# A change to a kernel

A Trainium2 kernel in Tile. Each change is traced through the code before it is run; then its result is given, and at the end why.

## The inputs

From the reference program:

~~~python
D_MODEL = 1024
BATCH = 1
SEQ = 512
DEPTH = 2
N_A = DEPTH // 2
N_B = DEPTH - N_A
N_HEADS = 16
HEAD_DIM = D_MODEL // N_HEADS
CONV_W = 31
FFN_DIM = 2816
FFN_CONV_W = 3
PLE_DIM = 256
Q_BLOCK = 128
LN_EPS = 1e-5
DN_ALPHA = (2.0 * DEPTH) ** 0.25
DN_BETA = (8.0 * DEPTH) ** -0.25
DEPTH_2 = 1
HEAD_DIM_2 = 64
ROPE_DIM = HEAD_DIM_2 // 4
ROPE_THETA = 500000.0
DIFF_HEADS = 4
DIFF_V_DIM = 2 * HEAD_DIM_2
NSA_HEADS = 8
NSA_KV_HEADS = 2
NSA_GROUP = NSA_HEADS // NSA_KV_HEADS
N_BRANCH = 3
CMP_BLOCK = 32
CMP_STRIDE = 16
CMP_HIDDEN = 4 * HEAD_DIM_2
SEL_BLOCK = 64
SEL_TOP_N = 16
WINDOW = 512
D_FF = 2816
SEL_Q_CHUNK = 64
MIX_WIDTH = DIFF_HEADS * DIFF_V_DIM + NSA_HEADS * HEAD_DIM_2
IN_SIZES = (DIFF_HEADS * 2 * HEAD_DIM_2, DIFF_HEADS * 2 * HEAD_DIM_2, DIFF_HEADS * DIFF_V_DIM,
            NSA_HEADS * HEAD_DIM_2) + (NSA_KV_HEADS * HEAD_DIM_2,) * 6 + (NSA_HEADS * N_BRANCH,)
IN_WIDTH = sum(IN_SIZES)
EPS = 1e-6
NEG_INF = -1e30
FORCE_SCORE = 1e9
def setup_inputs(seed=0):
    out = dict(first_inputs(seed))
    for name, value in second_inputs(seed + 1).items():
        if name != "x":
            out[name + "_2"] = value
    return out
def setup_inputs(seed=0):
    import zlib
    import numpy as np
    out = dict(_drawn_inputs(seed))
    spreads = {}
    factors = {'a_pw1_b': 4.302,
     'a_ln_g': 4.801,
     'a_ln_b': 4.452,
     'ffn_conv_b': 6.452,
     'lambda_k2_2': 40.875,
     'cmp_pe_k_2': 25.554,
     'a_pw2_b': 3.458}
    for name, (base, spread) in spreads.items():
        noise = np.random.default_rng([zlib.crc32(name.encode()), seed]).standard_normal(out[name].shape)
        drawn = base * np.exp(spread * noise) if base else spread * noise
        out[name] = jnp.asarray(drawn.astype(out[name].dtype))
    for name, factor in factors.items():
        out[name] = (out[name] * factor).astype(out[name].dtype)
    return out
~~~

## The kernel

This version passes the check below. Parts that the changes do not touch are left out, as marked.

~~~python
import math
from contextlib import ExitStack, contextmanager
import numpy as np
import concourse.bass as bass
import concourse.tile as tile
from concourse import mybir
from concourse.masks import make_identity
from concourse._compat import with_exitstack
F32 = mybir.dt.float32
F32R = mybir.dt.float32r
BF16 = mybir.dt.bfloat16
AF = mybir.ActivationFunctionType
OP = mybir.AluOpType
AX = mybir.AxisListType
P = 128
S = 512
D = 1024
F = 2816
ND = D // P
WCOLS = 4 * 264
NW = 4
# ... lines 22 to 29 stand in the diff
CPRIO = 50
KROWS = {"wv0": ((0, 4), (4, 8)), "wv1": ((0, 4), (4, 8)), "wvs": ((0, 3), (3, 6), (6, 8))}
SCALE = 0.125
ON_POOL = (0, 1, 2)
NF = F // P
CONV_W = 31
# ... lines 36 to 38 left out
A = (0, 256)
B = (256, 512)
# ... lines 41 to 57 left out
def body(ctx: ExitStack, tc: tile.TileContext, ins, outs, stop=99):
# ... lines 59 to 63 left out
    resp = ctx.enter_context(tc.tile_pool(name="res", bufs=1))
    tmp = ctx.enter_context(tc.tile_pool(name="tmp", bufs=2))
# ... lines 66 to 69 left out
    Pools.aux, Pools.mm = (ctx.enter_context(tc.tile_pool(name=f"ps_{t}", bufs=2, space=PSUM)) for t in ("aux", "mm"))
    @contextmanager
    def banks(**kinds):
        with ExitStack() as es:
            for t, n in kinds.items():
                setattr(Pools, t, es.enter_context(tc.tile_pool(name=f"ps_{t}", bufs=n, space=PSUM, reuse_waits="tile")))
# ... lines 76 to 85 left out
    def more_weights(n):
        with tc.tile_pool(name="wx", bufs=n, reuse_waits="tile") as Pools.more:
# ... lines 88 to 91 left out
    def dense():
        Pools.mturn = 0
        with banks(mx=4), tc.tile_pool(name="nrm", bufs=2, reuse_waits="tile") as Pools.nrm:
            yield
    def sbuf(name):
        return tc.tile_pool(name=name, bufs=1, reuse_waits="tile")
# ... lines 98 to 103 left out
    def wstage(src, nk=8, gain=None):
        w = wst.tile([P, WCOLS], F32, name="w", tag="w")
        n = nk * src.shape[-1]
        nc.sync.dma_start(w[:, :n].rearrange("p (k b) -> p k b", k=nk), src)
        if gain is not None:
            b = src.shape[-1]
            nc.gpsimd.tensor_mul(w[:, :n].rearrange("p (k b) -> p k b", k=nk), w[:, :n].rearrange("p (k b) -> p k b", k=nk),
                                 gain.unsqueeze(2).to_broadcast([P, nk, b]))
        return w[:, :n]
    def wsplit(w, nk=8, eng=None, place=None):
        n = w.shape[-1]
        if place:
            h, l = place
        else:
            pool = wsp if Pools.turn % (NW + Pools.extra) < NW else Pools.more
            Pools.turn += 1
            h = pool.tile([P, WCOLS], F32R, name="wh", tag="wh")
            l = pool.tile([P, WCOLS], F32R, name="wl", tag="wl")
        nc.scalar.activation(h[:, :n], w, AF.Copy)
        (eng or nc.vector).tensor_sub(l[:, :n], w, h[:, :n])
        return tuple(t[:, :n].rearrange("p (k b) -> p k b", k=nk) for t in (h, l))
    def wload(src, nk=8, eng=None):
        w = wstage(src, nk)
        with tc.high_priority(offset=WPRIO):
            return wsplit(w, nk, eng)
    def gemm(acc, w, xs, c=FULL, k0=0, start=True, stop=True):
# ... lines 130 to 140 left out
    def split(dst, src, c=FULL, eng=None):
# ... lines 142 to 174 left out
    class LayerNorm:
# ... lines 176 to 180 left out
        def add(self, m):
            y = self.ys[m][:, self.s]
            if self.n == 0:
                with tc.high_priority(offset=PRIO):
                    self.shift(y)
            nc.vector.tensor_sub(y, y, self.cs)
            self.more(m, y)
# ... lines 188 to 208 left out
        def finish(self):
# ... lines 210 to 213 left out
            mq = tmp.tile([P, 4], F32, name="mq", tag="mq")
# ... lines 215 to 226 left out
            self.bc = tmp.tile([P, 2, 256], F32, name="bc", tag="bc")
# ... lines 228 to 233 left out
    class RMSNorm:
# ... lines 235 to 238 left out
        def add(self, m):
            y = self.ys[m][:, self.s]
            if self.n == 0:
                nc.scalar.activation(self.s2, y, AF.Square)
            else:
                sq = Pools.nrm.tile([P, 256], F32, name="sq", tag="sq")
                nc.scalar.activation(sq, y, AF.Square)
                self.eng.tensor_add(self.s2, self.s2, sq)
            self.n += 1
# ... lines 248 to 254 left out
        st = tmp.tile([P, 4], F32, name="st", tag="st")
# ... lines 256 to 268 left out
    def rms_to_res(rn, g, after):
        bc = tmp.tile([P, 256], F32, name="rb", tag="bc")
# ... lines 271 to 278 left out
    class Rows:
        bc, by = None, None
# ... lines 281 to 290 left out
            Rows.bc = resp.tile([P, S], F32, name="rows", tag="rows")
# ... lines 292 to 299 left out
        with tc.high_priority(offset=LATE if rn.c is B else 0):
# ... lines 301 to 312 left out
        with tc.high_priority(offset=LATE2 if ln.c is B else 0):
            Rows.by[ln.c] = nx.finish(Rows.bc[:, ln.s])
    def tail(src, xs, evac, norm, after, nk=8, lag=8):
# ... lines 316 to 342 left out
    def conformer():
# ... lines 344 to 347 left out
        with more_weights(1), sbuf("conv") as cp, sbuf("convy") as yp_:
# ... lines 349 to 375 left out
            def conv_pe_parts(m):
# ... lines 377 to 387 left out
                for k0 in range(0, CONV_W, 4):
                    nk = min(4, CONV_W - k0)
                    ds.append([cp.tile([P, 4, P], F32R, name=t, tag=t, bufs=8) for t in ("dh", "dl")])
                    for dst, src in zip(ds[-1], (whr.bitcast(F32), wlo)):
                        nc.gpsimd.affine_select(
                            out=dst[:, :nk], in_=src[:, k0:k0 + nk].unsqueeze(2).to_broadcast([P, nk, P]),
                            pattern=[[0, nk], [-1, P]], compare_op=OP.is_equal, fill=0.0,
# ... lines 395 to 443 left out
    def conformer_out():
        def evac(m, ps, c):
            c = slice(*c)
            nc.vector.tensor_add(res[m][:, c], res[m][:, c], ps[:, c])
        tail(lambda m: ins["pw2"][m], xs, evac, lambda c: LayerNorm(res, c),
             lambda ln: ln_to_x(ln, "mix_g0", "mix_b0"))
    def ffn(i, after):
        with ExitStack() as es:
            fp = es.enter_context(sbuf("ffn"))
# ... lines 453 to 477 left out
            def up(f, c=FULL, st=None):
                st = {} if st is None else st
                if not st:
                    st["w"] = wload(ins["gate"][i, f]), wload(ins["up"][i, f])
                    st["last"] = fp.tile([P, 2], F32, name="last", tag="last", bufs=HEAD) if c is A else None
                    hs[f] = (fp.tile([P, S], F32R, name="hh", tag="hh", bufs=10),
                             fp.tile([P, S], F32R, name="hl", tag="hl", bufs=10))
# ... lines 485 to 500 left out
            def evac(m, ps, c):
                c = slice(*c)
                nc.vector.tensor_add(res[m][:, c], res[m][:, c], ps[:, c])
# ... lines 504 to 517 left out
    def sticks():
        with more_weights(2), sbuf("att") as ap:
# ... lines 520 to 553 left out
            def values(m, jjs=(0, 1), st=None):
                st = {} if st is None else st
                if not st:
                    st["w"] = [wload(ins["wv"][m // 2, h], 4) for h in range(2)]
                    vv[m] = vv[m + 1] = ap.tile([P, 4, 2, 256], F32R, name="vst", tag="vst", bufs=2)
                for jj in jjs:
                    pv = mmps("pv")
                    for j2 in range(2):
                        j = 2 * jj + j2
                        js = slice(j * P, (j + 1) * P)
                        o = pv[:, j2 * 256:(j2 + 1) * 256]
                        for k in range(ND):
                            wh, wl = (t[:, k % 4, :] for t in st["w"][k // 4])
                            xh, xl = xs[k]
                            nc.tensor.matmul(o, xh[:, js], wh, start=k == 0, stop=False)
                            nc.tensor.matmul(o, xh[:, js], wl, start=False, stop=False)
                            nc.tensor.matmul(o, xl[:, js], wh, start=False, stop=k == ND - 1)
                    src = pv.rearrange("p (j a b d) -> p j a b d", j=2, a=2, b=2)
                    dst = vv[m][:, 2 * jj:2 * jj + 2]
                    for b, h0, l0 in ((0, 0, 64), (1, 192, 128)):
                        hi, lo = dst[:, :, :, h0:h0 + 64], dst[:, :, :, l0:l0 + 64]
                        nc.scalar.activation(hi, src[:, :, :, b], AF.Copy)
                        nc.vector.tensor_sub(lo, src[:, :, :, b], hi)
                return st
# ... lines 578 to 581 left out
            def head(m, b):
                rows = slice(64 * b, 64 * b + 64)
                (qh, ql), (kh, kl) = ((h[rows], l[rows]) for h, l in qk[m])
                zs, Ls = [], {}
                for u, n in zip(UNITS, WIDTH):
                    z = bank("mm" if m >= ZM and UNITS.index(u) in ZN else "z", "z")
                    for j, at, q0 in u:
                        js = slice(j * P, (j + 1) * P)
# ... lines 590 to 606 left out
                pav = auxps("pav")
                nmm = 0
                for u, n, z in zip(UNITS, WIDTH, zs):
                    for j, at, q0 in u:
                        for j2 in range(3, j - 1, -1):
                            lh, ll, at2, q2 = Ls[j2]
# ... lines 613 to 637 left out
            for m in range(ND):
# ... lines 639 to 641 left out
                if m + 2 < ND:
                    project(m + 2)
                    if m % 2 == 0:
                        values(m + 2)
            for m in range(ND):
                x = tmp.tile([P, S], F32, name="x", tag="ct")
                nc.vector.tensor_add(x, xs[m][0], xs[m][1])
                split(xs[m], os_[m])
                nc.scalar.activation(res[m], x, AF.Copy, scale=ALPHA)
    def sticks_out(after):
        def evac(m, ps, c):
            c = slice(*c)
            nc.vector.tensor_add(res[m][:, c], res[m][:, c], ps[:, c])
# ... lines 655 to 662 stand in the diff
                s = slice(*c)
                if not st:
                    st["w"] = wload(ins[f"{n}_gate"][f]), wload(ins[f"{n}_up"][f])
                    hs[f] = (fp.tile([P, S], F32R, name="hh", tag="hh", bufs=9),
                             fp.tile([P, S], F32R, name="hl", tag="hl", bufs=9))
# ... lines 668 to 670 left out
                ct = tmp.tile([P, S], F32, name="ct", tag="ct")[:, :c[1] - c[0]]
# ... lines 672 to 682 left out
            for k0, k1 in ((0, 6), (6, 14)):
# ... lines 684 to 686 left out
                for m in range(ND):
                    po = mmps("po")
                    gemm(po, wload(ins[f"{n}_down"][m][:, k0:k1], k1 - k0), [hs[k] for k in range(k0, k1)])
                    if k0 == 0:
                        nc.scalar.activation(acc[m], po, AF.Copy)
                    else:
                        nc.vector.tensor_add(acc[m], acc[m], po)
            while f < NF:
                up(f)
                f += 1
            def evac(m, ps, c):
                c = slice(*c)
                nc.vector.tensor_add(acc[m][:, c], acc[m][:, c], ps[:, c])
# ... lines 700 to 716 stand in the diff
            nc.vector.tensor_copy(cmask, cmaskf)
            identb = lp.tile([P, P], BF16, name="identb")
            nc.vector.tensor_copy(identb, ident)
            negf = tmp.tile([P, P], F32, name="negf", tag="bc")
            nc.gpsimd.memset(negf, 0.0)
            nc.gpsimd.affine_select(out=negf, in_=negf, pattern=[[-1, P]], compare_op=OP.is_ge, fill=-1e30,
                                    base=0, channel_multiplier=1)
            negb = lp.tile([P, P], BF16, name="negb")
# ... lines 725 to 740 left out
            gates = mp.tile([P, 4, 24], F32, name="gates")
# ... lines 742 to 749 left out
            class Stream:
                waiting = []
                done = set()
                @staticmethod
                def later(gen, n=1):
                    Stream.waiting.append([n, gen])
                @staticmethod
                def tick(flush=False):
                    for item in list(Stream.waiting):
                        item[0] -= 1
                        if item[0] <= 0 or flush:
                            try:
# ... lines 762 to 785 stand in the diff
                specs.append((src, nk, gain, place))
# ... lines 787 to 795 stand in the diff
                n = c[1] - c[0]
                r = mp.tile([P, S], F32, name="r", tag="r", bufs=RB)[:, :n]
                u = swapped[rotate_steps.turn % SW][:, :n]
                rotate_steps.turn += 1
                nc.scalar.activation(r, ps[:, s], AF.Copy)
                for h in range(0, P, 64):
                    nc.scalar.dma_start(u[h:h + 8], r[h + 8:h + 16])
# ... lines 803 to 812 stand in the diff
                else:
                    nc.vector.scalar_tensor_tensor(dst[1][:, s], t, sc, dst[0][:, s], op0=OP.mult, op1=OP.subtract)
                Stream.done.add(name)
            rotate_steps.turn = 0
            def feat(b, dst, name=None, sc=1.0, cs=(A, B), kind="mm", evac=None):
                w = use(b)
                ps = bank(kind, "pf")
                for c in cs:
                    for k in (0, 4):
                        gemm(ps, w, xs[k:k + 4], c, k, start=k == 0, stop=k == 4)
                        yield 1.31
                c = (cs[0][0], cs[-1][1])
                Stream.later(evac(ps) if evac else rotate_steps(ps, dst, c, sc, name))
            def rows(bs, evac, js=range(4), g0=None, kind="mm", name=None):
                ws = [tuple(t[:, k] for t in w) for w in map(use, bs) for k in range(w[0].shape[1])]
                n = ws[0][0].shape[-1]
                def out(j, pv, last):
                    r = Rows.by[A if j < 2 else B][:, j % 2:j % 2 + 1]
                    if g0 is not None:
                        nc.scalar.activation(gates[:, j, g0:g0 + n - 256], pv[:, 256:n], AF.Copy, scale=r)
                    evac(j, pv, r)
                    if last:
                        Stream.done.add(name)
                    return
                    yield
                for j in js:
                    pv = bank(kind, "pv")
                    t = slice(j * P, (j + 1) * P)
                    o = pv[:, :n]
                    for k in range(ND):
                        wh, wl = ws[k]
                        xh, xl = xs[k]
                        nc.tensor.matmul(o, xh[:, t], wh, start=k == 0, stop=False)
                        nc.tensor.matmul(o, xh[:, t], wl, start=False, stop=False)
                        nc.tensor.matmul(o, xl[:, t], wh, start=False, stop=k == ND - 1)
                        if k % 4 == 3:
                            yield 1.31
                    Stream.later(out(j, pv, j == js[-1]))
# ... lines 851 to 857 left out
            class Softmax:
# ... lines 859 to 861 left out
                def unit(self, u, n):
# ... lines 863 to 868 left out
                    for i, at in u:
                        w = max((i + 1) * P, 256)
                        qs = slice(i * P, (i + 1) * P)
# ... lines 872 to 887 left out
                def units(self):
                    return [lambda u=u, n=n: self.unit(u, n) for u, n in zip(QUNITS, QWIDTH)]
# ... lines 890 to 893 left out
                def scale(self):
# ... lines 895 to 901 left out
            class Turned:
                turn = 0
# ... lines 904 to 907 left out
                def turn_unit(self, u, n):
                    zt = bank("zt", "zt")
# ... lines 910 to 918 left out
                    else:
                        ah, al = (lp2.tile([P, S], F32R, name=a, tag=a, bufs=AH) for a in ("ah", "al"))
                        w = slice(0, n)
                    nc.scalar.activation(ah[:, w], zt[:, w], AF.Copy)
                    nc.vector.tensor_sub(al[:, w], zt[:, w], ah[:, w])
                    self.out[u] = (ah, al)
                def times_values(self, u):
                    ah, al = self.out[u]
                    for j, at, q0 in u:
                        self.products(j, q0, ah[:, at:at + S - q0], al[:, at:at + S - q0])
                def steps(self):
# ... lines 930 to 939 stand in the diff
                def evac(j, pv, r):
# ... lines 941 to 960 stand in the diff
                    nc.gpsimd.memset(xp[:, :, 256:264], 0.0)
                    xr = tmp.tile([P, S], F32, name="xr", tag="ct")
                    nc.vector.tensor_mul(xr, ps, Rows.bc)
                    yield 1
                    for g in range(2):
                        src = xr[64 * g:64 * g + 64].rearrange("p (n two) -> p two n", two=2)
                        for par in range(2):
# ... lines 968 to 974 stand in the diff
                hls = {}
                def offset(k0):
                    st = tmp.tile([P, 4, 64], F32, name="st", tag="sg")
                    hl = lp2.tile([P, 4, 2, 64], F32R, name="sthl", tag="sthl", bufs=1)
                    for k in range(4):
                        nc.vector.tensor_scalar(st[:, k].rearrange("p (g c) -> p g c", g=2),
                                                xp[:, :, k0 + k:k0 + k + 249:8], pe[:, i, k0 + k:k0 + k + 1], None, op0=OP.add)
                    nc.scalar.activation(hl[:, :, 0], st, AF.Copy)
# ... lines 983 to 985 left out
                for k0 in range(0, 16, 4):
# ... lines 987 to 989 left out
                    for k in range(4):
                        lhs = hls[k0][:, k].rearrange("p a b -> p (a b)")
                        nc.tensor.matmul(ph[:, :256], lhs, wh[:, k], start=k0 + k == 0, stop=False)
                        nc.tensor.matmul(ph[:, :256], lhs, wl[:, k], start=False, stop=k0 + k == 15)
                    yield 0.87
                def rest():
                    hid = tmp.tile([P, 256], F32, name="hid", tag="ct")
                    nc.scalar.activation(hid, ph[:, :256], AF.Copy)
                    yield 1
                    pf = auxps("pf")
                    for f in range(2):
# ... lines 1001 to 1009 stand in the diff
                            nc.tensor.matmul(po[:, :64], w2[:, f], ge[:, f], start=f == 0, stop=f == 1)
# ... lines 1011 to 1017 stand in the diff
                                                 po[64 * g:64 * g + 64, 32 * g:32 * g + 32], AF.Copy)
                        nc.scalar.activation(kcd[0], kf, AF.Copy)
                        nc.vector.tensor_sub(kcd[1], kf, kcd[0])
                    else:
                        for g in range(2):
                            rw = slice(32 * g, 32 * g + 32)
                            h0 = 64 * g
                            nc.scalar.activation(vcd[rw, g, h0:h0 + 64], po[rw, :64], AF.Copy)
                            nc.vector.tensor_sub(vcd[rw, g, 64 - h0:128 - h0], po[rw, :64], vcd[rw, g, h0:h0 + 64])
# ... lines 1027 to 1029 left out
            def compressed(q, t, out):
# ... lines 1031 to 1047 left out
                nc.vector.tensor_mul(sc, sc, cmask[:, 1].unsqueeze(2).to_broadcast([P, 4, 2, 32]))
                sm = tmp.tile([P, 8], F32, name="csm", tag="csm")
                nc.vector.tensor_reduce(sm, flat, axis=AX.X, op=OP.add)
                nc.vector.tensor_scalar_max(sm, sm, 0.5)
                nc.vector.reciprocal(sm, sm)
                nc.vector.tensor_mul(sm.rearrange("p (i g) -> p i g", g=2), sm.rearrange("p (i g) -> p i g", g=2),
                                     gates[:, :, t:t + 5:4])
                nc.vector.tensor_mul(flat, flat, sm.unsqueeze(2).to_broadcast([P, 8, 32]))
                yield 1
# ... lines 1057 to 1067 stand in the diff
                    r1 = p1.factors()
                    nc.vector.tensor_scalar_mul(r1, r1, nlam)
                    p1.scale()
                    for u, a, b in zip(QUNITS, p0.parts, p1.parts):
                        for i, at in u:
                            s = slice(at, at + (i + 1) * P)
                            nc.vector.scalar_tensor_tensor(a[:, s], a[:, s], r0[:, i:i + 1], b[:, s],
# ... lines 1075 to 1081 stand in the diff
                        for w, a in ((vh, ah), (vh, al), (vl, ah)):
                            nc.tensor.matmul(pav[:, q0:], w[:, j, hs], a, start=n[0] == 0, stop=n[0] == 11,
                                             skip_group_check=True)
                            n[0] += 1
                    def norm():
                        o = os_[h]
                        nc.scalar.activation(o, pav, AF.Copy)
                        sq = tmp.tile([P, S], F32, name="osq", tag="ct")
                        nc.scalar.activation(sq, o, AF.Square)
                        yield 1
                        rs = rms_sums(sq, 4, 0)
                        yield 2
                        bc = tmp.tile([P, S], F32, name="obc", tag="bc")
                        rms_spread(rs, 4, bc)
                        yield 1
                        nc.vector.tensor_mul(o, o, bc)
# ... lines 1098 to 1106 stand in the diff
                    p.scale()
# ... lines 1108 to 1118 stand in the diff
                        if br == 1:
                            return
                        while not st["pc"]:
                            Stream.tick()
                        nc.tensor.matmul(pav, vcd[:, g], st["pc"][0], start=False, stop=True, skip_group_check=True)
                        def out():
                            rw, orow = slice(64 * g, 64 * g + 64), slice(64 - 64 * g, 128 - 64 * g)
                            other = tmp.tile([P, S], F32, name="other", tag="bc")
                            nc.scalar.activation(other[rw], pav[orow], AF.Copy)
                            nc.vector.tensor_add(os_[4 + t][rw], pav[rw], other[rw])
                            Stream.done.add(f"n{t}{g}")
                            return
# ... lines 1131 to 1252 stand in the diff
                x = tmp.tile([P, S], F32, name="x", tag="ct")
                (nc.vector if m == 7 else nc.gpsimd).tensor_add(x, xs[m][0], xs[m][1])
                split(xs[m], os_[m], eng=nc.vector if m > 5 else nc.gpsimd)
                nc.scalar.activation(res[m], x, AF.Copy)
    def mixer_out(after):
        with sbuf("mixo") as mp:
            acc = [mp.tile([P, S], F32, name=f"acc{m}", tag=f"acc{m}") for m in range(ND)]
            def evac(m, ps, c):
                c = slice(*c)
                nc.scalar.activation(acc[m][:, c], ps[:, c], AF.Copy)
# ... lines 1263 to 1288 left out
    with banks(zt=2, z=2):
# ... lines 1290 to 1310 left out
def layout(a):
# ... lines 1312 to 1318 left out
    for _, src, how in VECS:
# ... lines 1320 to 1332 left out
    for name, src in (("gate", "ffn_w_gate"), ("up", "ffn_w_up"), ("down", "ffn_w_down"),
                      ("pleg", "ple_w_gate"), ("plep", "ple_w_proj")):
        o[name] = np.stack([blocks(a[src][i]) for i in range(2)])
    o["wq"], o["wk"], o["wo"] = blocks(a["b_wq"][0]), blocks(a["kv_wk"]), blocks(a["b_wo"][0])
    o["wv"] = np.ascontiguousarray(
        a["kv_wv"].reshape(2, 4, P, 4, 256).transpose(3, 0, 2, 1, 4))
    for n, src in (("f1", "ff1"), ("f2", "ff2")):
        for t in ("gate", "up", "down"):
            o[f"{n}_{t}"] = blocks(a[f"{src}_w_{t}_2"][0])
    w = a["w_in_2"][0]
    dq, dk, dv, nq, kc, vc, ks, vs, kw, vw, gl = np.split(
        w, np.cumsum([512, 512, 512, 512, 128, 128, 128, 128, 128, 128]), axis=1)
    nq = nq.reshape(D, 2, 4, 64).transpose(0, 2, 1, 3).reshape(D, 512)
# ... lines 1346 to 1352 stand in the diff
    wo = a["w_out_2"][0]
    o["wout"] = blocks(np.concatenate(
        [wo[:512], wo[512:].reshape(2, 4, 64, D).transpose(1, 0, 2, 3).reshape(512, D)], axis=0))
    o["lam"] = np.ascontiguousarray(np.concatenate(
        [a[f"lambda_{n}_2"] for n in ("q1", "q2", "k1", "k2")], axis=0).T)
    o["pe"] = np.ascontiguousarray(np.stack(
        [a[f"cmp_pe_{n}_2"][0].reshape(16, P).T for n in "kv"], axis=1))
    o["cw1"] = np.ascontiguousarray(np.stack(
# ... lines 1361 to 1366 left out
    rope = np.zeros((P, 2, S), np.float32)
# ... lines 1368 to 1378 left out
def kernel(**inputs):
# ... lines 1380 to 1383 left out
    ins = {
# ... lines 1385 to 1393 left out
~~~

## The check

Each version is built for the chip and then run in the instruction-level simulator with its race detector on. The run must end, and the outputs must be finite and agree with the reference within bounds. A version can fail by a data race, a semaphore race, a deadlock, NaN or inf, wrong values, a read of memory that it has not written, or a refusal by the build. The simulator fills memory that was never written with NaN and refuses most reads of bytes that still belong to an earlier tile. Tile gives a tile its slot at its first write; tiles of one tag take their slots in the order in which the code first writes them, while other ready work may be reordered; a deadlock over slots is found when the kernel is built.

## Change 1, to the kernel above

~~~diff
--- before.py
+++ after.py
@@ -22,8 +22,14 @@
 HEAD = 4
 PRIO = 600
 LK, AH, PB, RB, SW = 1, 3, 3, 2, 2
-LOAD_AHEAD, SPLIT_AHEAD, SPARE = 3, 2, True
-US = (14.0, 8.0, 8.0, 4.0, 4.0, 4.0, 4.0, 2.0)
+LOAD_AHEAD, SPLIT_AHEAD = 3, 2
+GPRIO, APRIO = 400, 0
+FIRST, Y1, Y2 = 6, 3, 2
+US = 4.4
+GELU = -2 * math.sqrt(2 / math.pi)
+PATTERNS = {4: "zzfuufzuufuzfufu", 7: "zzfuufzuufzufzufuzfz", 0: "uufufuufuu"}
+ORDER = ("n00", "n01", "n10", "n11", "t0", "n20", "n21", "t1", "n30", "t2", "n31", "t3")
+REST = ("t0", "v0", "q0 free", "q2", "t0 free", "t1", "q1 free", "q3", "t1 free", "t2", "v0 free", "v1", "t2 free", "t3")
 WPRIO = 400
 ZM, ZN, QB = 7, (1,), 3
 LATE, LATE2 = 0, 0
@@ -655,8 +661,8 @@
         tail(lambda m: ins["wo"][m], xs, evac, lambda c: LayerNorm(res, c), after)
     def swiglu(n, after):
         with ExitStack() as es:
-            fp = es.enter_context(sbuf("swi"))
-            acc = [fp.tile([P, S], F32, name=f"acc{m}", tag=f"acc{m}") for m in range(ND)]
+            ap, fp = (es.enter_context(sbuf(t)) for t in ("acc", "swi"))
+            acc = [ap.tile([P, S], F32, name=f"acc{m}", tag=f"acc{m}") for m in range(ND)]
             hs = {}
             def up(f, c=FULL, st=None):
                 st = {} if st is None else st
@@ -700,17 +706,20 @@
             tail(lambda m: ins[f"{n}_down"][m][:, 14:22], [hs[k] for k in range(14, 22)], evac,
                  lambda c: RMSNorm(acc, c), after)
     def mixer():
-        with sbuf("mixa") as lp, sbuf("mixb") as mp, sbuf("mixc") as lp2, sbuf("mixd") as vp:
+        with sbuf("mixa") as lp, sbuf("mixb") as mp, sbuf("mixq") as mq, sbuf("mixc") as lp2, sbuf("mixd") as vp:
             last_keys = [tuple(lp.tile([P, S], F32R, name=f"z{t}{i}", tag=f"z{t}{i}") for t in "hl") for i in range(LK)]
             os_ = res
             mgain = vec[:, VEC["mpre"]:VEC["mpre"] + ND]
             rope = mp.tile([P, 2, S], F32, name="rope")
             nc.sync.dma_start(rope, ins["rope"])
-            for s in (slice(*A), slice(*B)):
-                nc.vector.tensor_mul(rope[:, :, s], rope[:, :, s], Rows.bc[:, s].unsqueeze(1).to_broadcast([P, 2, 256]))
             swapped = [mp.tile([P, S], F32, name=f"sw{i}", tag=f"sw{i}") for i in range(SW)]
-            for t in swapped:
-                nc.gpsimd.memset(t, 0.0)
+            with tc.high_priority(offset=GPRIO):
+                for t in swapped:
+                    nc.gpsimd.memset(t, 0.0)
+            for c in (A, B):
+                with tc.high_priority(offset=GPRIO if c is A else 0):
+                    s = slice(*c)
+                    nc.vector.tensor_mul(rope[:, :, s], rope[:, :, s], Rows.bc[:, s].unsqueeze(1).to_broadcast([P, 2, 256]))
             cmaskf = tmp.tile([P, 2, 4, 32], F32, name="cmaskf", tag="sg")
             nc.sync.dma_start(cmaskf, ins["cmask"])
             cmask = lp.tile([P, 2, 4, 32], BF16, name="cmask")
@@ -762,24 +771,32 @@
                                 item[0] = next(item[1])
                             except StopIteration:
                                 Stream.waiting.remove(item)
+            def step():
+                if fill.wait and fill.wait not in Stream.done:
+                    return False
+                fill.wait = None
+                x = next(fill.gen, None)
+                if x is None:
+                    return False
+                if isinstance(x, str):
+                    fill.wait = x
+                    return step()
+                fill.debt -= x
+                return True
             def fill(us):
                 fill.debt += us
                 Stream.tick()
-                while fill.debt > 0:
-                    try:
-                        fill.debt -= next(fill.gen)
-                    except StopIteration:
-                        fill.debt = 0
-                        break
+                while fill.debt > 0 and step():
                     Stream.tick()
-            fill.debt = 0.0
+                fill.debt = min(fill.debt, 2.0)
+            fill.debt, fill.wait = 0.0, None
             def need(*names):
+                n = 0
                 while not all(n in Stream.done for n in names):
-                    try:
-                        fill.debt -= next(fill.gen)
-                        Stream.tick()
-                    except StopIteration:
-                        Stream.tick(True)
+                    step()
+                    Stream.tick()
+                    n += 1
+                    assert n < 1000, names
             specs = []
             loaded, ready = [], []
             def plan(src, nk=8, gain=None, place=None):
@@ -787,9 +804,11 @@
                 return len(specs) - 1
             def use(i):
                 for n in range(len(loaded), min(i + 1 + LOAD_AHEAD, len(specs))):
-                    loaded.append(wstage(*specs[n][:3]))
+                    with tc.high_priority(offset=GPRIO if n < FIRST else 0):
+                        loaded.append(wstage(*specs[n][:3]))
                 for n in range(len(ready), min(i + 1 + SPLIT_AHEAD, len(specs))):
-                    ready.append(wsplit(loaded[n], specs[n][1], place=specs[n][3]))
+                    with tc.high_priority(offset=WPRIO if n < FIRST else 0):
+                        ready.append(wsplit(loaded[n], specs[n][1], place=specs[n][3]))
                 return ready[i]
             def rotate_steps(ps, dst, c, sc, name=None):
                 s = slice(*c)
@@ -803,10 +822,10 @@
                     nc.scalar.dma_start(u[h + 8:h + 16], r[h:h + 8])
                 t = tmp.tile([P, S], F32, name="t", tag="ct")[:, :n]
                 nc.vector.tensor_mul(t, ps[:, s], rope[:, 0, s])
-                yield 2
+                yield Y1
                 nc.gpsimd.tensor_mul(u, u, rope[:, 1, s])
                 nc.gpsimd.tensor_add(t, t, u)
-                yield 1
+                yield Y2
                 nc.scalar.activation(dst[0][:, s], t, AF.Copy, scale=sc)
                 if sc == 1.0:
                     nc.vector.tensor_sub(dst[1][:, s], t, dst[0][:, s])
@@ -930,10 +949,10 @@
                     t = [lambda u=u, n=n: self.turn_unit(u, n) for u, n in zip(UNITS, KWIDTH)]
                     m = [lambda u=u: self.times_values(u) for u in UNITS]
                     return t, m
-            def pair(h, l, bufs):
-                return tuple(mp.tile([P, S], F32R, name=n, tag=n, bufs=bufs) for n in (h, l))
-            def values(of):
-                return tuple(vp.tile([P, 4 * 256], F32R, name=n + of, tag=n + of)[:, :].rearrange("p (j d) -> p j d", j=4)
+            def pair(h, l, bufs, pool=mp):
+                return tuple(pool.tile([P, S], F32R, name=n, tag=n, bufs=bufs) for n in (h, l))
+            def values():
+                return tuple(vp.tile([P, 4 * 256], F32R, name=n, tag=n).rearrange("p (j d) -> p j d", j=4)
                              for n in ("vh", "vl"))
             def diff_value(vd):
                 vh, vl = vd
@@ -941,20 +960,19 @@
                     nc.scalar.activation(vh[:, j], pv[:, :256], AF.Copy, scale=r)
                     nc.vector.scalar_tensor_tensor(vl[:, j], pv[:, :256], r, vh[:, j], op0=OP.mult, op1=OP.subtract)
                 return evac
-            def nsa_value(vn):
-                vs = [t.rearrange("p j (g d) -> p j g d", g=2) for t in vn]
-                def evac(j, pv, r):
-                    for b, t in enumerate(vs):
-                        for g, h0 in ((0, 0), (1, 64)):
-                            src = pv[:, b * P + g * 64:b * P + g * 64 + 64]
-                            hi, lo = t[:, j, g, h0:h0 + 64], t[:, j, g, 64 - h0:128 - h0]
-                            nc.scalar.activation(hi, src, AF.Copy, scale=r)
-                            nc.vector.scalar_tensor_tensor(lo, src, r, hi, op0=OP.mult, op1=OP.subtract)
-                    if j == 3:
-                        nc.scalar.activation(gates, gates, AF.Sigmoid)
-                return vs, evac
+            def nsa_value(j, pv, r):
+                src = pv[:, :256].rearrange("p (b g d) -> p b g d", b=2, g=2)
+                hi, lo = vn[:, j, :, 0:4:3], vn[:, j, :, 1:3]
+                nc.scalar.activation(hi, src, AF.Copy, scale=r)
+                for b in range(2):
+                    nc.vector.scalar_tensor_tensor(lo[:, b], src[:, b], r, hi[:, b], op0=OP.mult, op1=OP.subtract)
+                if j == 3:
+                    nc.vector.tensor_scalar(gates, gates, -1.0, 80.0, op0=OP.mult, op1=OP.min)
+                    nc.scalar.activation(gates, gates, AF.Exp)
+                    nc.vector.tensor_scalar(gates, gates, 1.0, None, op0=OP.add)
+                    nc.vector.reciprocal(gates, gates)
             def compress(i, b, bw):
-                w2 = tmp.tile([P, 2, P], F32, name="w2", tag="w2", bufs=1)
+                w2 = lp.tile([P, 2, P], F32, name=f"w2{i}", tag=f"w2{i}")
                 nc.sync.dma_start(w2, ins["cw2"][i])
                 xp = lp2.tile([P, 528], F32, name="xp", tag="xp").rearrange("p (g n) -> p g n", g=2)
                 def evac(ps):
@@ -968,7 +986,6 @@
                             nc.scalar.activation(xp[64 * par:64 * par + 64, g, :256], src[:, par], AF.Copy)
                     Stream.done.add(f"x{i}")
                 yield from feat(b, None, evac=evac)
-                yield from compress.between[i]()
                 while f"x{i}" not in Stream.done:
                     Stream.tick()
                 ph = mmps("ph")
@@ -1001,9 +1018,20 @@
                         for h in range(2):
                             nc.tensor.matmul(pf[:, f * 64:f * 64 + 64], hid[:, f * P:(f + 1) * P],
                                              ident[:, h * 64:h * 64 + 64], start=h == 0, stop=h == 1)
-                    ge = tmp.tile([P, 2, 64], F32, name="ge", tag="ge", bufs=1)
-                    nc.scalar.activation(ge, pf[:, :P].rearrange("p (f c) -> p f c", f=2), AF.Gelu_apprx_tanh)
-                    yield 2
+                    ge, gx = (tmp.tile([P, P], F32, name=n, tag=n, bufs=1) for n in ("ge", "gx"))
+                    nc.scalar.activation(gx, pf[:, :P], AF.Square)
+                    nc.vector.tensor_scalar(gx, gx, 0.044715 * GELU, GELU, op0=OP.mult, op1=OP.add)
+                    nc.scalar.activation(ge, pf[:, :P], AF.Copy)
+                    yield 1
+                    nc.vector.tensor_mul(gx, gx, ge)
+                    nc.vector.tensor_scalar(gx, gx, 80.0, None, op0=OP.min)
+                    nc.scalar.activation(gx, gx, AF.Exp)
+                    yield 1
+                    nc.vector.tensor_scalar(gx, gx, 1.0, None, op0=OP.add)
+                    nc.vector.reciprocal(gx, gx)
+                    nc.vector.tensor_mul(ge, ge, gx)
+                    ge = ge.rearrange("p (f c) -> p f c", f=2)
+                    yield 1
                     po = auxps("po")
                     for f in range(2):
                         if i == 0:
@@ -1011,7 +1039,7 @@
                         else:
                             nc.tensor.matmul(po[:64, :64], ge[:, f], w2[:, f, :64], start=f == 0, stop=f == 1)
                     if i == 0:
-                        kf = tmp.tile([P, 64], F32, name="kf", tag="ge", bufs=1)
+                        kf = tmp.tile([P, 64], F32, name="kf", tag="gx", bufs=1)
                         nc.gpsimd.memset(kf, 0.0)
                         for g in range(2):
                             nc.scalar.activation(kf[64 * g:64 * g + 64, 32 * g:32 * g + 32],
@@ -1057,11 +1085,12 @@
                 zt = bank("zt", "zt")
                 for i in range(4):
                     nc.tensor.transpose(zt[:64, i * P:(i + 1) * P], sc[:, i].rearrange("p a b -> p (a b)"), ident)
-                pc = lp2.tile([P, S], F32R, name="pc", tag="pc", bufs=2)
+                pc = lp.tile([P, S], F32R, name="pc", tag="pc")
                 nc.scalar.activation(pc[:64], zt[:64], AF.Copy)
                 nc.vector.tensor_sub(pc[64:], zt[:64], pc[:64])
                 out.append(pc)
-            def diff_job(h, st):
+            def diff_job(h):
+                st = tiles[h]
                 p0, p1 = (Softmax(st["q"], st["k"], slice(64 * i, 64 * i + 64)) for i in range(2))
                 def combine():
                     r0 = p0.factors()
@@ -1075,7 +1104,7 @@
                                                            op0=OP.mult, op1=OP.add)
                 def use_():
                     hs = slice(h % 2 * P, (h % 2 + 1) * P)
-                    vh, vl = st["v"]
+                    vh, vl = vd[h // 2]
                     pav = auxps("pav")
                     n = [0]
                     def products(j, q0, ah, al):
@@ -1098,9 +1127,9 @@
                         nc.vector.tensor_scalar_mul(o, o, sub8)
                         Stream.done.add(f"o{h}")
                     return Turned(p0, products), lambda: Stream.later(norm())
-                return p0.units() + p1.units() + [combine], use_
+                return p0.units() + p1.units() + [combine], (use_, f"v{h // 2}", f"v{h // 2} free" if h % 2 else None)
             def nsa_job(t, g, br, st):
-                p = Softmax(st["q"], st["k"][br], slice(64 * g, 64 * g + 64))
+                p = Softmax(qs[t], (None, ks, kw)[br], slice(64 * g, 64 * g + 64))
                 def scale():
                     r = p.factors()
                     nc.vector.tensor_mul(r, r, gates[:, :, 8 * br + t + 4 * g])
@@ -1108,11 +1137,11 @@
                 def use_():
                     if br == 1:
                         st["pav"] = auxps("pav")
-                    pav, vt = st["pav"], st["v"][br]
+                    pav = st["pav"]
                     n = [0]
                     def products(j, q0, ah, al):
                         for a in (ah, al):
-                            nc.tensor.matmul(pav[:, q0:], vt[:, j, g], a, start=br == 1 and n[0] == 0, stop=False,
+                            nc.tensor.matmul(pav[:, q0:], vn[:, j, br - 1, 2 * g:2 * g + 2], a, start=br == 1 and n[0] == 0, stop=False,
                                              skip_group_check=True)
                             n[0] += 1
                     def end():
@@ -1131,122 +1160,100 @@
                             yield
                         Stream.later(out())
                     return Turned(p, products), end
-                return p.units() + [scale], use_
-            def weave(job, prev, us):
-                make, use_ = job if job else ([], None)
+                return p.units() + [scale], (use_, "vs256", None)
+            def weave(job, prev, us, mark=None):
+                make, use_ = job
+                using, after = [], None
                 if prev:
-                    t, end = prev()
+                    need(prev[1])
+                    t, end = prev[0]()
                     turn, times = t.steps()
-                    using = [turn[0], turn[1], times[0], turn[2], times[1], times[2], end]
-                else:
-                    using = []
-                n = max(len(make), len(using), 1)
-                im = iu = 0
-                for i in range(n):
-                    while im < len(make) * (i + 1) // n:
-                        make[im]()
-                        im += 1
-                    fill(us / n)
-                    while iu < len(using) * (i + 1) // n:
-                        using[iu]()
-                        iu += 1
+                    using, after = [turn[0], turn[1], times[0], turn[2], times[1], times[2], end], prev[2]
+                pattern = PATTERNS[len(make)]
+                for c in pattern:
+                    if c == "f":
+                        fill(us / pattern.count("f"))
+                    elif c == "z":
+                        make.pop(0)()
+                        if len(make) == 1:
+                            Stream.done.add(mark)
+                    elif using:
+                        using.pop(0)()
+                        if not using:
+                            Stream.done.add(after)
+                assert not make and not using
                 return use_
             win = ins["win"]
-            dq, dk, dv = pair("dqh", "dql", 1), pair("dkh", "dkl", 1), values("d")
-            vn = values("n")
-            ks, kw = pair("ksh", "ksl", 1), pair("kwh", "kwl", 1)
-            spare = [None, None]
-            if SPARE:
-                spare = [tuple(vp.tile([P, 2 * S + 256], F32R, name="p", tag="p", bufs=PB) for _ in range(2)),
-                         tuple(vp.tile([P, 4 * 256], F32R, name=n + "n", tag=n + "n") for n in ("vh", "vl"))]
-            def plan_rows(name):
-                return [plan(ins[f"{name}{h}"], k1 - k0, mgain[:, k0:k1]) for h, (k0, k1) in enumerate(KROWS[name])]
-            bq, bk = plan(win[0], gain=mgain), plan(win[4], gain=mgain)
-            bv = plan_rows("wv0")
-            bks, bkw = (plan(win[14 + i], gain=mgain, place=spare[i]) for i in range(2))
+            vn = vp.tile([P, 4, 2, 4, 64], F32R, name="vn")
+            ks, kw = pair("ksh", "ksl", 1, mq), pair("kwh", "kwl", 1, mq)
+            spare = [tuple(vp.tile([P, 2 * S + 256], F32R, name="p", tag="p", bufs=PB) for _ in range(2)),
+                     tuple(vp.tile([P, 4 * 256], F32R, name=n, tag=n) for n in ("vh", "vl"))]
+            def plan_rows(name, places=(None,) * 3):
+                return [plan(ins[f"{name}{h}"], k1 - k0, mgain[:, k0:k1], p)
+                        for (h, (k0, k1)), p in zip(enumerate(KROWS[name]), places)]
+            qs = {0: pair("qh", "ql", 2, mq)}
+            bqs, bks, bkw = {0: plan(win[8], gain=mgain)}, plan(win[14], gain=mgain), plan(win[15], gain=mgain)
+            bvs = plan_rows("wvs", [None] + spare)
             def firsts(c, js):
-                yield from feat(bq, dq, "t0q" + str(c[0]), SCALE, (c,), "zt")
-                yield from feat(bk, dk, "t0k" + str(c[0]), 1.0, (c,), "zt")
-                yield from rows(bv, diff_value(dv), js, 0, "z", "v0" + str(c[0]))
-                yield from feat(bks, ks, "ks" + str(c[0]), 1.0, (c,))
+                yield from feat(bqs[0], qs[0], "q0" + str(c[0]), SCALE, (c,), "zt")
+                yield from feat(bks, ks, "ks" + str(c[0]), 1.0, (c,), "zt")
                 yield from feat(bkw, kw, "kw" + str(c[0]), 1.0, (c,))
+                yield from rows(bvs, nsa_value, js, 0, "z", "vs" + str(c[0]))
             run(firsts(A, (0, 1)))
-            bvs = plan_rows("wvs")
-            bq0 = plan(win[8], gain=mgain)
-            bkc = plan(win[12], gain=mgain)
-            cw = [None, None]
-            cw[0] = [plan(ins["cw1"][0, n], 4) for n in range(4)]
-            bvc = plan(win[13], gain=mgain)
-            cw[1] = [plan(ins["cw1"][1, n], 4) for n in range(4)]
-            bt, bqn = {}, {0: bq0}
-            for t in range(1, 4):
-                bt[t] = plan(win[t], gain=mgain), plan(win[4 + t], gain=mgain)
-                bqn[t] = plan(win[8 + t], gain=mgain)
-                if t == 1:
-                    bv1 = plan_rows("wv1")
-            vs, nsa_evac = nsa_value(vn)
-            qs, dv1 = {}, [None]
-            tiles = {}
-            def nothing():
-                return
-                yield
-            compress.between = {0: nothing, 1: nothing}
+            bc, cw = {}, {}
+            for i in range(2):
+                bc[i] = plan(win[12 + i], gain=mgain)
+                cw[i] = [plan(ins["cw1"][i, n], 4) for n in range(4)]
+            bqs[1] = plan(win[9], gain=mgain)
+            bt, bv = {}, {}
+            for n in REST:
+                if len(n) > 2:
+                    continue
+                if n[0] == "q":
+                    bqs[int(n[1])] = plan(win[8 + int(n[1])], gain=mgain)
+                elif n[0] == "t":
+                    bt[int(n[1])] = [plan(win[i + int(n[1])], gain=mgain) for i in (0, 4)]
+                elif n[0] == "v":
+                    bv[int(n[1])] = plan_rows(f"wv{n[1]}")
+            vd, tiles = {}, {}
             def query(t):
-                qs[t] = pair("qh", "ql", 2)
-                yield from feat(bqn[t], qs[t], f"q{t}", SCALE)
+                qs[t] = pair("qh", "ql", 2, mq)
+                yield from feat(bqs[t], qs[t], f"q{t}", SCALE)
             def diff_qk(h):
                 tiles[h] = {"q": pair("dqh", "dql", 1), "k": pair("dkh", "dkl", 1)}
                 yield from feat(bt[h][0], tiles[h]["q"], f"t{h}q", SCALE)
                 yield from feat(bt[h][1], tiles[h]["k"], f"t{h}k")
+            def diff_v(i):
+                vd[i] = values()
+                yield from rows(bv[i], diff_value(vd[i]), name=f"v{i}")
             def products():
                 yield from firsts(B, (2, 3))
-                yield from rows(bvs, nsa_evac, g0=8, name="vs")
-                yield from query(0)
-                yield from compress(0, bkc, cw[0][0])
-                yield from compress(1, bvc, cw[1][0])
-                yield from diff_qk(1)
+                for i in range(2):
+                    yield from compress(i, bc[i], cw[i][0])
                 yield from query(1)
-                dv1[0] = values("d")
-                yield from rows(bv1, diff_value(dv1[0]), name="v1")
-                for t in (2, 3):
-                    yield from diff_qk(t)
-                    yield from query(t)
+                for n in REST:
+                    if len(n) > 2:
+                        yield n
+                    else:
+                        yield from {"q": query, "t": diff_qk, "v": diff_v}[n[0]](int(n[1]))
             fill.gen = products()
-            need("t0q256", "t0k256")
-            tiles[0] = {"q": dq, "k": dk}
-            prev = None
-            def add(job, us, *names):
-                nonlocal prev
-                need(*names)
-                prev = weave(job, prev, us)
-            def diff(h, us):
-                need(*((f"t{h}q", f"t{h}k") if h else ("t0q256", "t0k256")))
-                if h < 2:
-                    need("v0256")
-                    tiles[h]["v"] = dv
+            prev, pcs = None, {}
+            for n in ORDER:
+                if n[0] == "t":
+                    h = int(n[1])
+                    need(f"t{h}q", f"t{h}k")
+                    prev = weave(diff_job(h), prev, 2 * US, f"t{h} free")
                 else:
-                    need("v1")
-                    tiles[h]["v"] = dv1[0]
-                add(diff_job(h, tiles[h]), us)
-            def nsa(t, us):
-                need(f"q{t}", "ks256", "kw256", "vs")
-                pc = []
-                for g in range(2):
-                    st = {"q": qs[t], "k": {1: ks, 2: kw}, "v": {1: vs[0], 2: vs[1]}, "pc": pc}
-                    add(nsa_job(t, g, 1, st), us)
+                    t, g = int(n[1]), int(n[2])
+                    need(*((f"q{t}",) if t else ("q00", "q0256")), "ks0", "ks256")
+                    st = {"pc": pcs.setdefault(t, [])}
+                    prev = weave(nsa_job(t, g, 1, st), prev, US)
                     if g == 0:
                         need("c0", "c1")
-                        Stream.later(compressed(qs[t], t, pc))
-                    add(nsa_job(t, g, 2, st), us)
-            diff(0, US[0])
-            nsa(0, US[1])
-            diff(1, US[2])
-            nsa(1, US[3])
-            diff(2, US[4])
-            nsa(2, US[5])
-            diff(3, US[6])
-            nsa(3, US[7])
-            add(None, 0.0)
+                        Stream.later(compressed(qs[t], t, st["pc"]))
+                    need("kw0", "kw256")
+                    prev = weave(nsa_job(t, g, 2, st), prev, US, f"q{t} free" if g else None)
+            weave(([], None), prev, 0.0)
             while Stream.waiting:
                 Stream.tick()
             for m in range(ND):
@@ -1346,7 +1353,7 @@
     o["win"] = blocks(np.concatenate([dq, dk, nq, kc, vc, ks, kw], axis=1))
     gl = gl.reshape(D, 8, 3)
     gl = gl.transpose(0, 2, 1).reshape(D, 24)
-    for name, x in (("wv0", (dv[:, :256], gl[:, :8])), ("wv1", (dv[:, 256:],)), ("wvs", (vs, vw, gl[:, 8:]))):
+    for name, x in (("wv0", (dv[:, :256],)), ("wv1", (dv[:, 256:],)), ("wvs", (vs, vw, gl))):
         x = np.concatenate(x, axis=1).reshape(ND, P, -1).transpose(1, 0, 2)
         for h, (k0, k1) in enumerate(KROWS[name]):
             o[f"{name}{h}"] = np.ascontiguousarray(x[:, k0:k1])
~~~

### Trace

1. The hunks in order.
- Constants: `US = 4.4`, `Y1, Y2 = 3, 2`, patterns, `ORDER`, `REST`.
- `swiglu`: `acc` moves to its own pool.
- `mixer` opening: new pool `mq`; the `swapped` memsets and `rope` scaling get priorities.
- `step`/`fill`/`need`: string tokens name a wait, and debt is capped at 2.0.
- `use`: priorities for the first six specs.
- `rotate_steps`: delays 3 and 2.
- Values: one `vn` tile [P,4,2,4,64]; `gates` get Exp, add and reciprocal in place of Sigmoid.
- `compress`: `w2{i}` in `lp`, gelu by Exp, tags `ge` and `gx`, `kf` under tag `gx`.
- `pc`: from `lp2` with bufs=2 to `lp` with one slot per tag.
- Jobs: the use stage carries a needed name and a done mark. `weave` walks a pattern.
- Driver: `firsts` now computes q0, ks, kw and the NSA rows. The job order starts with `n00`.
- Host layout: all 24 gate columns go to `wvs`, none to `wv0`.

2. `swiglu`: `acc` tags and shapes are unchanged and `ap` stays open in the same ExitStack. It closes.

3. Layout and row widths: `wvs` has 128+128+24 = 280 columns, so the widest piece is 3*280 = 840, below WCOLS 1056. Placed in `spare[0]` it needs 840 of 2*512+256 = 1280. In `spare[1]` it needs 2*280 = 560 of 1024. With `g0` = 0 the write is `gates[:, j, 0:24]`, the full row. `wv0` at 256 columns, called with g0 None, writes no gates. The `is not None` test accepts 0. It closes.

4. `vn` slots: `hi` = slots 0 and 3, `lo` = slots 1:3. For g=0 the operand `2*g:2*g+2` is hi, lo; for g=1 it is lo, hi. The old code wrote hi at `h0` = 0 or 64 and lo at `64 - h0`, the same placement. `hi` is [P,2,2,64] and `src` is [P,2,2,64]. The PSUM operand is only the first tensor input of the subtraction. It closes.

5. Gelu: `gx` = GELU*x*(1+0.044715*x*x), capped at 80, then x/(1+exp(gx)). With GELU = -2*sqrt(2/pi) that is the tanh form. exp(80) is about 5.5e34, finite in fp32. `kf` takes the `gx` slot after the multiply that last reads `gx`. It closes. The gate formula 1/(1+exp(min(-x,80))) is a sigmoid as well.

6. Patterns: for 4 jobs "zzfuufzuufuzfufu" has 4 z, 7 u and 5 f. `p.units()` gives one entry per QUNITS; with `scale` the length must be 4, so QUNITS has three. For 7 jobs, "zzfuufzuufzufzufuzfz" has 7 z and 7 u. The 0 pattern "uufufuufuu" has 7 u. The final `weave(([], None), ...)` works. It closes.

7. Question: does the first NSA job read gates that exist? `scale` issues `nc.vector.tensor_mul(r, r, gates[:, :, 8 * br + t + 4 * g])`, reading all four j. The first job waits only for `"q00", "q0256", "ks0", "ks256"`. `need(prev[1])`, the only request for "vs256", runs under `if prev:`, and `prev` is None here. So the count decides.

8. `need` by hand, from `firsts(B, (2, 3))`, one step and one tick per pass:
- Steps 1, 2: q0 B, k=0 and k=4.
- Step 3: queues q0's rotation; ks k=0. Step 4: ks k=4.
- Step 5: queues ks's rotation with n=1; kw k=0. The tick takes it to 0, runs to `yield Y1`, and stores 3.
- Step 6: kw k=4, ks counter 2. Step 7: queues kw's rotation; rows j=2 first half, counter 1.
- Step 8: j=2 second half, counter 0, runs to `yield Y2`, stores 2.
- Step 9: queues out(2); j=3 first half. The tick runs out(2), ks counter 1.
- Step 10: j=3 second half, up to its `yield 1.31`. ks counter 0, so "ks256" is done and `need` ends.
`Stream.later(out(3, ...))` comes only when the generator resumes after that yield. It is not queued yet.

9. Do the fills in the first `weave` bring it in? Ten steps subtract 10*1.31, so the debt is -13.1. Before the fourth z come three f, each adding 4.4/5 = 0.88, giving -10.46. `while fill.debt > 0 and step()` never steps. Even all five leave -8.7. So `scale` is emitted with `gates[:, 3]` unwritten by out(3), and with the Exp and reciprocal of `if j == 3` not yet emitted. The fault is certain in program order: j=3 reads bytes that nothing printed wrote, and j 0..2 read raw logits. Lines 742-749 after the tile's creation are left out; even a memset there could not give the right gates.

10. Which failure is met first? The next `need("vs256")` emits out(3) after `scale`. Its activation writes `gates[:, 3, 0:24]`, a WAR on `scale`'s read, and reads `pv` of j=3. That `pv` is in `bank("z")`, from `rows(..., "z", ...)`, and `banks(zt=2, z=2)` gives two slots. Tiles of a tag take slots in order: pv j=2, pv j=3, then the score tiles of the Softmax units.

11. The bank of `Softmax.unit` is in left-out lines. The printed uses fit "z": `head` takes scores from `bank(..., "z")`, the transposes take "zt", and aux and mm serve products. If so, unit 0 takes the slot of pv j=2, free after out(2). If unit 1 needs the slot of pv j=3, that is free only after every access including out(3)'s gates copy. That copy waits for `scale`. `scale` needs `p.factors()` over all units, unit 1 included. The ring is unit 1, pv j=3 release, gates copy, `scale`, unit 1. Reordering ready work cannot open it, since none of the four is ready. A cycle over a slot is found when the kernel is built.

12. Do the `spare` tiles add to this? Tag "p" has three slots and two are placed weights. Their last readers are the row matmuls of j=3, emitted at step 10, so the units' p tiles can follow. No further block there.

13. `pc` in one slot: t=1's `pc` waits for t=0's last product, which is emitted in the n01 use stage, in the weave of `t0`. t=1's starts no earlier than n10 g=0, so order is kept there. Other t keep the order likewise: n20 follows `t0` and n11's use. It closes.

14. Weighing: the early gates read is certain from the printed lines. If unit 1 needs the slot of pv j=3, it becomes a slot cycle that the build meets before any simulated read. If not, the unwritten read of `gates[:, 3]` shows first in the simulator, or wrong gates after it. The forecast is a deadlock over the z slots, with the unwritten read as the alternative.

Verdict before the run: it deadlocks (chance of passing: 4 in 100).

### Result

The version read memory that it had not written, or went out of bounds.

~~~text
RuntimeError: Attempt to read data for sbuf tensor gates_16299 (id: 1950) accessed memory that's potentially conflicting with
  - wh_15774 (line 126, id: 1893)
~~~

## Trying a fix

Step 9 found it: `scale` reads `gates_16299` (id 1950) before out(3) writes column 3, so those bytes still count as `wh_15774`'s (line 126, id 1893). The first job's request must name "vs256" before its `weave`, covering the write, Exp and reciprocal.

~~~diff
--- before.py
+++ after.py
@@ -1246,5 +1246,5 @@
                 else:
                     t, g = int(n[1]), int(n[2])
-                    need(*((f"q{t}",) if t else ("q00", "q0256")), "ks0", "ks256")
+                    need(*((f"q{t}",) if t else ("q00", "q0256")), "ks0", "ks256", "vs256")
                     st = {"pc": pcs.setdefault(t, [])}
                     prev = weave(nsa_job(t, g, 1, st), prev, US)
~~~

One more pass of `need` resumes the generator, queues out(3) and starts the first half of `compress(0, ...)`; the tick then emits the gate arithmetic and marks "vs256". The score read of j=3's bank also precedes the units, so the ring feared in step 11 is absent. One compression bank opens earlier, but its completion depends on no score. Later jobs find the mark set. A value error hidden so far remains the main risk. Chance of passing: 80 in 100.

The patched version passed the check.

The run confirms that naming "vs256" ahead of the first `weave` suffices; it was not run on a chip. This cures the fault. In program order the first job's score units now come after `out(3)` and one compression step, although only `scale` needs the gates. The try's "The score read of j=3's bank" is wrong: `out(3)` reads NSA row products there, not scores. Its "first half of `compress(0, ...)`" is too much as well: that pass emits only the first of the four `gemm` steps of the `feat` that opens `compress`.

## Why change 1 failed

A multiply may use the gates only after their last write and the arithmetic on them, and Tile takes that order from the code's order: a read issued before its write gets no wait on it. The stated check refuses most reads of bytes that still belong to an earlier tile.

Before the change, `nsa` asked for "vs" ahead of its jobs, and `diff(0, US[0])` ran first. The change left the request to the use stage of the previous job, and the first job has none.

A chip would be harmed too: by the code's order, the multiply uses stale bytes for j=3 and raw scaled logits for the rest (not run).

The trace in hindsight. Steps 7 to 9 reached the cause, and their counts hold. Steps 10 and 11 went wrong. They took unit 1 to need the slot of pv j=3, though unit 0's slot frees after its own reads, then closed a ring through the release of pv j=3 and the gates copy. No printed line makes unit 1 need the slot of pv j=3. The build found no cycle, so that ring did not exist. Step 14 then ranked this assumed cycle above the unwritten read, which it had itself called certain. Ranking by certainty would have given the right forecast.

Step 13 also misplaces a weave. `ORDER` runs n00, n01, n10, n11, t0, so the branch 2 products of n01 are emitted in the first weave of n10, not in that of `t0`. That weave still precedes `Stream.later(compressed(...))` for t=1, so its conclusion for that pair stands.

Step 10 also names the wrong request: after the first weave of `n00` the driver runs `need("c0", "c1")`, and its first step already queues `out(3)`, before any `need("vs256")`. In the failing version it still comes after `scale`; in the patched version it comes before the weave.

To carry over. When jobs are reordered and waits hang on the previous job, check the first job, which has none: list each tile its own stages read and find the `need` that covers the last write. Rank a read shown unwritten above a slot cycle that rests on an assumed slot.
